# A change to a kernel

A Trainium2 kernel in raw Bass. Each change is traced through the code before it is run; then its result is given, and at the end why.

## The inputs

From the reference program:

~~~python
D_MODEL = 1024
BATCH = 1
SEQ = 1024
DEPTH = 2
PLE_DIM = 256
HEAD_DIM = 128
A_HEADS = D_MODEL // HEAD_DIM
A_WIDTH = A_HEADS * HEAD_DIM
B_HEADS = D_MODEL // HEAD_DIM
B_WIDTH = B_HEADS * HEAD_DIM
MIX_HEADS = A_HEADS + B_HEADS
EVEN_WIDTH = A_WIDTH + B_WIDTH
EVEN_IN = 3 * A_WIDTH + 3 * B_WIDTH + 2 * B_HEADS + EVEN_WIDTH
LRU_WIDTH = 2 * D_MODEL
LRU_BLOCKS = 16
LRU_BLOCK = LRU_WIDTH // LRU_BLOCKS
LRU_C = 8.0
CONV_WIDTH = 4
CHUNK = 64
N_EVEN = (DEPTH + 1) // 2
N_ODD = DEPTH // 2
EPS = 1e-6
kernel_name = "hybrid_hgrn2_gdn_rglru_trunk"
_drawn_inputs = setup_inputs
def setup_inputs(seed: int = 0) -> dict:
    key = jax.random.key(seed)
    ks = jax.random.split(key, 24)
    f32 = jnp.float32
    nrm = lambda k, shp: jax.random.normal(k, shp, f32)
    dt = jnp.exp(jax.random.uniform(ks[7], (N_EVEN, B_HEADS), f32,
                                    minval=float(np.log(1e-3)), maxval=float(np.log(1e-1))))
    a_base = jax.random.uniform(ks[18], (N_ODD, LRU_WIDTH), f32, minval=0.9, maxval=0.999)
    sig = a_base ** (1.0 / LRU_C)
    return {
        "x": nrm(ks[0], (BATCH, SEQ, D_MODEL)),
        "p": nrm(ks[1], (DEPTH, BATCH, SEQ, PLE_DIM)),
        "even_norm": 1.0 + 0.02 * nrm(ks[2], (N_EVEN, D_MODEL)),
        "even_w_in": nrm(ks[3], (N_EVEN, D_MODEL, EVEN_IN)) * D_MODEL ** -0.5,
        "hgrn_lb_logits": 0.5 * nrm(ks[4], (N_EVEN, A_WIDTH)),
        "gdn_conv_w": nrm(ks[5], (N_EVEN, CONV_WIDTH, 3 * B_WIDTH)) * CONV_WIDTH ** -0.5,
        "gdn_a_log": jnp.log(jax.random.uniform(ks[6], (N_EVEN, B_HEADS), f32, minval=1.0, maxval=16.0)),
        "gdn_dt_bias": dt + jnp.log(-jnp.expm1(-dt)),
        "even_head_norm": 1.0 + 0.02 * nrm(ks[8], (N_EVEN, EVEN_WIDTH)),
        "even_w_out": nrm(ks[9], (N_EVEN, EVEN_WIDTH, D_MODEL)) * EVEN_WIDTH ** -0.5,
        "odd_norm": 1.0 + 0.02 * nrm(ks[10], (N_ODD, D_MODEL)),
        "odd_w_in": nrm(ks[11], (N_ODD, D_MODEL, 2 * LRU_WIDTH)) * D_MODEL ** -0.5,
        "lru_conv_w": nrm(ks[12], (N_ODD, CONV_WIDTH, LRU_WIDTH)) * CONV_WIDTH ** -0.5,
        "lru_conv_b": 0.01 * nrm(ks[13], (N_ODD, LRU_WIDTH)),
        "lru_w_a": nrm(ks[14], (N_ODD, LRU_BLOCKS, LRU_BLOCK, LRU_BLOCK)) * LRU_BLOCK ** -0.5,
        "lru_b_a": 0.01 * nrm(ks[15], (N_ODD, LRU_WIDTH)),
        "lru_w_x": nrm(ks[16], (N_ODD, LRU_BLOCKS, LRU_BLOCK, LRU_BLOCK)) * LRU_BLOCK ** -0.5,
        "lru_b_x": 0.01 * nrm(ks[17], (N_ODD, LRU_WIDTH)),
        "lru_lambda": jnp.log(sig) - jnp.log1p(-sig),
        "odd_w_out": nrm(ks[19], (N_ODD, LRU_WIDTH, D_MODEL)) * LRU_WIDTH ** -0.5,
        "ple_norm": 1.0 + 0.02 * nrm(ks[20], (DEPTH, D_MODEL)),
        "ple_gate_w": nrm(ks[21], (DEPTH, D_MODEL, D_MODEL)) * D_MODEL ** -0.5,
        "ple_proj_w": nrm(ks[22], (DEPTH, PLE_DIM, D_MODEL)) * (0.5 * PLE_DIM ** -0.5),
        "final_norm": 1.0 + 0.02 * nrm(ks[23], (D_MODEL,)),
    }
def setup_inputs(seed=0):
    import zlib
    import numpy as np
    out = dict(_drawn_inputs(seed))
    spreads = {}
    factors = {'even_norm': 2.706,
     'even_head_norm': 5.336,
     'odd_norm': 6.074,
     'lru_b_a': 64.0,
     'lru_b_x': 45.023,
     'ple_norm': 64.0,
     'final_norm': 8.466,
     'lru_conv_b': 8.0}
    for name, (base, spread) in spreads.items():
        noise = np.random.default_rng([zlib.crc32(name.encode()), seed]).standard_normal(out[name].shape)
        drawn = base * np.exp(spread * noise) if base else spread * noise
        out[name] = jnp.asarray(drawn.astype(out[name].dtype))
    for name, factor in factors.items():
        out[name] = (out[name] * factor).astype(out[name].dtype)
    return out
~~~

## The kernel

This version passes the check below. Parts that the changes do not touch are left out, as marked.

~~~python
from contextlib import ExitStack
import concourse.bass as bass
from concourse import mybir
F32 = mybir.dt.float32
F32R = mybir.dt.float32r
U8 = mybir.dt.uint8
ACT = mybir.ActivationFunctionType
ALU = mybir.AluOpType
P = 128
HALF = 512
CHUNK = 128
LEVELS = 7
# ... lines 13 to 15 left out
class Step:
    def __init__(self, sem, per_turn):
        self.sem, self.per_turn = sem, per_turn
    def at(self, turn, n):
        return turn * self.per_turn + n
def after(eng, step, turn, n):
    eng.wait_ge(step.sem, step.at(turn, n))
def spread(pieces, weights):
    total, sums = sum(weights), [sum(weights[:n + 1]) for n in range(len(weights))]
    return [int(pieces * s / total + 0.5) for s in sums]
def build_trunk(nc, x_in, p_in, even_norm, even_w_in, lb_logits, gdn_conv_w, gdn_a_log, gdn_dt_bias,
# ... lines 27 to 29 left out
    _, T, D = x_in.shape
    KD = D // P
    NC = T // CHUNK
    HC = NC // 2
    HEADS = D // P
    BLOCKS = lru_w_a.shape[1]
    KP = p_in.shape[3] // P
# ... lines 37 to 39 left out
    with ExitStack() as ctx:
# ... lines 41 to 58 left out
        w1 = sb("w1", [P, T])
        w2 = sb("w2", [P, T])
# ... lines 61 to 74 left out
        work = [ctx.enter_context(nc.psum_tensor(f"work{i}", [P, HALF], F32)) for i in range(4)]
# ... lines 76 to 109 left out
        w_split = step("weights_split", 0)
        dense_ready = step("dense_ready", 0)
        taken = [step(f"dense_taken{n}", 0) for n in range(2)]
# ... lines 113 to 141 left out
        y_ready = [step("hgrn_y_ready", 1), step("gdn_y_ready", 1)]
# ... lines 143 to 182 left out
        l_y = [step(f"lru{u}_y_ready", 1) for u in range(2)]
# ... lines 184 to 195 left out
        f_kept = step("final_kept", 2 * NC)
# ... lines 197 to 277 stand in the diff
                assert self.point == len(self.upto) and self.at == len(self.pieces)
        block = ctx.enter_context(nc.Block())
        @block.sync
        def _(sp):
            def load_rows(src, slot, at):
                n = src.shape[0]
                sp.dma_start(w1[at:at + n, slot * P:(slot + 1) * P], src).then_inc(vec_in.sem, 16)
# ... lines 285 to 294 left out
            sp.dma_start(tiny[0:HEADS, 1:2], gdn_a_log.rearrange("a (h b) -> (a h) b", b=1)).then_inc(small_in.sem, 16)
            sp.dma_start(tiny[0:HEADS, 2:3], gdn_dt_bias.rearrange("a (h b) -> (a h) b", b=1)).then_inc(small_in.sem, 16)
            def load(src, before, width=P):
                if before is not None:
                    sp.wait_ge(w_split.sem, before)
                dst = w_stage[:, :] if len(src.shape) == 2 else w_stage[:, :].rearrange("p (k n) -> p k n", n=P)
                sp.dma_start(dst, src).then_inc(w_in.sem, 16)
# ... lines 302 to 304 left out
            sp.wait_ge(cleared.sem, 1)
# ... lines 306 to 311 left out
            def even_columns(u, n, head):
                return w_even[:, bass.ds(starts[u][n] + head * P, P)].rearrange("(k p) n -> p k n", p=P)
            def odd_columns(u, n, turn):
                at = n * BLOCKS * P + u * P
# ... lines 316 to 331 stand in the diff
                sp.dma_start(cv[:, 0:2, :].rearrange("p a b -> p (a b)").rearrange("p (c q) -> p c q", q=KP * P),
                             p_in[i, 0].rearrange("(c t) q -> t c q", t=P)).then_inc(p_loaded.sem, 16)
                for n in range(KP):
                    load(ple_proj_w[i][n * P:(n + 1) * P, :], place.split(n - 1))
                for n in range(KD):
                    load(ple_gate_w[i][:, n * P:(n + 1) * P].rearrange("(k p) n -> p k n", p=P), place.split(KP + n - 1))
            sp.wait_ge(y_ready[1].sem, HEADS)
            load_ple(0, PLE0)
            def load_gates(turn, u):
                sp.dma_start(w1[:, :].rearrange("p (a b) -> p a b", b=P)[:, 2 * u, :],
                             lru_w_a[0][bass.ds(turn * 2 + u, 1)].rearrange("g i j -> i (g j)")).then_inc(l_in[u].sem, 16)
                sp.dma_start(w1[:, :].rearrange("p (a b) -> p a b", b=P)[:, 2 * u + 1, :],
                             lru_w_x[0][bass.ds(turn * 2 + u, 1)].rearrange("g i j -> i (g j)")).then_inc(l_in[u].sem, 16)
            for n in range(ODD_N):
                load(odd_columns(0, n, 0), PRE_ODD.split(n - 1))
# ... lines 347 to 368 stand in the diff
            load_ple(1, PLE1)
            for c in range(NC):
                sp.wait_ge(f_kept.sem, 2 * c + 2)
                sp.dma_start(out[0, c * P:(c + 1) * P, :], (w1, w2)[c % 2][:, :]).then_inc(stored[c % 2].sem, 16)
            for n in range(2):
                sp.wait_ge(stored[n].sem, 16 * NC // 2)
        @block.gpsimd
        def _(pool):
            build = zb[:, :, :].rearrange("p a b -> p (a b)")[:, 0:(2 * LEVELS + 1) * P].rearrange("p (a b) -> p a b", b=P)
            count = [0]
            def link(ins):
                count[0] += 1
                ins.then_inc(made.sem, 1)
                pool.wait_ge(made.sem, count[0])
# ... lines 383 to 405 left out
            def split(slot, loaded, used):
                pool.wait_ge(w_in.sem, loaded)
                if used is not None:
                    pool.wait_ge(dense_ready.sem, used)
                pool.sem_inc(split_begun.sem, 1)
                pool.tensor_scalar(w_high[:, slot, :], w_stage[:, :], 1.0, 0.0, ALU.mult, ALU.add)\
                    .then_inc(w_split_high.sem, 1)
            def rest(slot, n):
# ... lines 414 to 469 stand in the diff
                    r = three(bank[:, :], w_high[:, slot, w], w_low[:, slot, w],
                              half(xh[:, k, :], h), half(xl[:, k, :], h), k == 0, k == KD - 1)
                else:
                    w = slice(n * P, (n + 1) * P)
                    r = three(bank[:, :], w_high[:, slot, w], w_low[:, slot, w],
                              half(yh[:, u, :], h), half(yl[:, u, :], h), True, True)
                if last:
                    r.then_inc(dense_ready.sem, 1)
# ... lines 478 to 493 left out
            for k in range(KD + 2):
# ... lines 495 to 502 left out
                if k == 1:
# ... lines 504 to 510 stand in the diff
            for k in range(KD):
# ... lines 512 to 514 left out
                              half(xh[:, k, :], h), half(xl[:, k, :], h), k == 0, k == KD - 1)
# ... lines 516 to 525 stand in the diff
                for c in range(NC):
                    at = 32 * i
# ... lines 528 to 536 left out
            def hgrn(turn, fill):
# ... lines 538 to 581 left out
            def gdn(turn, fill):
# ... lines 583 to 589 left out
                for i in range(2):
                    after(pe, b_rooted, turn, 2 * i + 2)
                    after(pe, b_rows, turn, 2)
                    at = 32 * i
# ... lines 594 to 640 left out
                for c in range(NC):
                    before = state[:, c % 2, :]
                    if c == 0:
                        after(pe, b_inv, turn, 4 * LEVELS - 2)
                    else:
                        after(pe, c_state, turn, c)
                        pe.matmul(work[0][:, 0:P], chunk(k_b, c), before, start=True, stop=True).then_inc(c_ks.sem, 1)
# ... lines 648 to 666 left out
            def lru(u, turn, fill):
                fill()
                after(pe, l_in[u], turn, 32)
                after(pe, l_conv[u], turn, TAPS)
                blocks = w1[:, :].rearrange("p (a b) -> p a b", b=P)
                for i in range(2):
                    for h in range(2):
                        r = pe.matmul(work[2 * i + h][:, :], blocks[:, 2 * u + i, :], half(cv[:, 0, :], h),
                                      start=True, stop=True)
# ... lines 676 to 693 stand in the diff
                for k in range(KP):
# ... lines 695 to 700 left out
                for k in range(KD):
                    norm_sum(n_norm, k)
# ... lines 703 to 710 stand in the diff
                        for h in range(2):
                            r = three(dense[2 * pair + h][:, :], w_high[:, slot, w], w_low[:, slot, w],
                                      half(yh[:, k, :], h), half(yl[:, k, :], h), k == 0, k == KP - 1)
                    r.then_inc(dense_ready.sem, 1)
                after(pe, norm_rooted, n_norm, 2)
                for n in range(KD + 2):
                    if n < KD:
# ... lines 718 to 724 stand in the diff
            for k in range(KD):
# ... lines 726 to 742 stand in the diff
            for c in range(NC):
# ... lines 744 to 749 left out
                    r.then_inc(f_turned.sem, 1)
# ... lines 751 to 774 stand in the diff
            def norm_root(n):
# ... lines 776 to 783 left out
            def norm(n, split=True):
                norm_root(n)
                if split:
                    for k in range(KD):
                        after(act, norm_scaled, n, k + 1)
                        act.activation(xh[:, k, :], (w1, w2)[k % 2][:, :], ACT.Copy).then_inc(norm_high.sem, 1)
# ... lines 790 to 817 left out
            act.wait_ge(dense_ready.sem, 1)
# ... lines 819 to 822 left out
            for h in range(2):
                act.activation(w1[0:HEADS, h * HALF:(h + 1) * HALF], dense[h][0:HEADS, :], ACT.Abs, bias=dt)\
                    .then_inc(row_step.sem, 1)
                act.activation(w2[0:HEADS, h * HALF:(h + 1) * HALF], dense[h][0:HEADS, :], ACT.Relu, bias=dt)\
                    .then_inc(row_step.sem if h == 0 else taken[0].sem, 1)
            act.wait_ge(row_step.sem, 5)
# ... lines 829 to 836 stand in the diff
                    .then_inc(row_cols.sem, 1)
# ... lines 838 to 850 left out
            def hgrn(turn, fill):
# ... lines 852 to 875 left out
            def gdn(turn, fill):
# ... lines 877 to 906 left out
                for l in range(LEVELS):
                    if l:
                        for h in range(2):
                            after(act, b_u, turn, 2 * l + h + 1)
                            act.activation(half(w2, h), work[2 * h][:, :], ACT.Copy).then_inc(b_ukept.sem, 1)
                        fill()
                    fill()
                for c in range(NC):
# ... lines 915 to 917 left out
                    act.activation(chunk(w2, c), work[1][:, 0:P], ACT.Copy).then_inc(c_vn.sem, 1)
                    fill()
                head_out(1, turn, q_b, raw[0])
                fill()
# ... lines 922 to 947 stand in the diff
                norm_root(n_norm)
                for k in range(KD):
                    keep(k)
                    after(act, norm_scaled, n_norm, k + 1)
                    act.activation(xh[:, k, :], (w1, w2)[k % 2][:, :], ACT.Copy).then_inc(norm_high.sem, 1)
# ... lines 953 to 959 stand in the diff
                        g = (w1, w2)[n % 2]
                        act.activation(half(g, 0), dense[2 * pair][:, :], ACT.Sigmoid).then_inc(p_gate.sem, 1)
                        act.activation(half(g, 1), dense[2 * pair + 1][:, :], ACT.Sigmoid).then_inc(taken[pair].sem, 1)
# ... lines 963 to 972 stand in the diff
                fill()
                for i in range(2):
                    after(act, l_gates[u], turn, i + 1)
                    for h in range(2):
                        act.activation(half(cv[:, 1 + i, :], h), work[2 * i + h][:, :], ACT.Sigmoid,
                                       bias=uc[:, 5 + i:6 + i]).then_inc(l_sig[u].sem, 1)
                after(act, l_sig[u], turn, 2)
                act.activation(za[:, u, :], za[:, u, :], ACT.Silu).then_inc(l_silu[u].sem, 1)
                fill()
                after(act, l_sig[u], turn, 2)
                act.activation(za[:, 2, :], cv[:, 1, :], ACT.Tanh, scale=uc[:, 8:9]).then_inc(l_exp[u].sem, 1)
# ... lines 984 to 1003 stand in the diff
                c = i // 2
# ... lines 1005 to 1007 left out
# ... lines 1008 to 1019 stand in the diff
# ... lines 1020 to 1106 left out
            def hgrn(turn, fill):
# ... lines 1108 to 1125 left out
                for l in range(LEVELS):
# ... lines 1127 to 1129 left out
                    done = 1 + 3 * l
# ... lines 1131 to 1144 left out
                for c in range(NC - 1):
                    if c % HC == 0:
                        after(dve, a_kv, turn, c // HC + 1)
                    kv, now = in_half(work[2 + c // HC], c), chunk(w2, c)
# ... lines 1149 to 1157 left out
            def gdn(turn, fill):
# ... lines 1159 to 1258 left out
                for c in range(NC):
# ... lines 1260 to 1271 left out
                                                     op0=ALU.mult, op1=ALU.add).then_inc(c_state.sem, 1)
# ... lines 1273 to 1286 stand in the diff
                        after(dve, p_high, i, 2 * k + h + 1)
                        dve.tensor_tensor(half(yl[:, k, :], h), work[2 * k + h][:, :],
# ... lines 1289 to 1296 stand in the diff
            ple(0, PLE0, 1)
            after(dve, p_added, 0, KD)
            norm(2)
            def lru(u, turn, fill):
# ... lines 1301 to 1324 left out
                    .then_inc(l_vec[u].sem, 1)
# ... lines 1326 to 1335 stand in the diff
                fill()
# ... lines 1337 to 1339 left out
                fill()
# ... lines 1341 to 1354 stand in the diff
            for k in range(KD):
# ... lines 1356 to 1361 left out
def kernel(**inputs):
# ... lines 1363 to 1368 left out
    for name in _INS:
        a = _np.ascontiguousarray(inputs[name])
        arrays[f"in_{name}_dram"] = a
        args.append(nc.dram_tensor(f"in_{name}_dram", a.shape, _mybir.dt.from_np(a.dtype), kind="ExternalInput").ap())
    shape = inputs["x"].shape
    args.append(nc.dram_tensor("out_0_dram", shape, _mybir.dt.from_np(_np.dtype("float32")), kind="ExternalOutput").ap())
# ... lines 1375 to 1377 left out
~~~

## The check

Each version is built for the chip and then run in the instruction-level simulator with its race detector on. The run must end, and the outputs must be finite and agree with the reference within bounds. A version can fail by a data race, a semaphore race, a deadlock, NaN or inf, wrong values, a read of memory that it has not written, or a refusal by the build. The simulator fills memory that was never written with NaN and refuses most reads of bytes that still belong to an earlier tile.

## Change 1, to the kernel above

~~~diff
--- before.py
+++ after.py
@@ -197,81 +197,128 @@
         stored = [step(f"output{n}_stored", 0) for n in range(2)]
         def proj(u, n):
             return [("P", u, i) for i in range(n)]
-        def outp(u):
-            return [("O", u, n) for n in range(KD)]
-        def turn_steps(n, first, last):
-            now, ahead = proj(1, n), [] if last else proj(0, n)
-            late = [] if first else [("V", 1, r) for r in range(KD)]
-            return [now[:n // 2] + late + now[n // 2:], ahead[:n // 2] + outp(0) + ahead[n // 2:]]
-        def n_steps(n, first=False, last=False):
-            return sum(len(w) for w in turn_steps(n, first, last))
-        def n_tiles(n, first=False, last=False):
-            return sum(kind == "P" or r == 0 for w in turn_steps(n, first, last) for kind, _, r in w)
+        def outp(u, kind="O"):
+            return [(kind, u, n) for n in range(KD)]
+        class DenseStep:
+            def __init__(self, what, pair, tile, nth):
+                self.what, self.pair, self.tile, self.nth = what, pair, tile, nth
+                self.pieces = 2 if what[0] in "OV" else 2 * KD
+        class Plan:
+            def __init__(self, pair, *windows):
+                self.steps, self.tiles, self.final, self.uses, self.windows = [], [], [], [0, 0], []
+                for window in windows:
+                    pieces = []
+                    for item in window:
+                        if isinstance(item, list):
+                            long = self.start(item[0], pair)
+                            pieces += [(long, k) for k in range(LEAD)]
+                            at = LEAD
+                            for what in item[1:]:
+                                short = self.start(what, 1 - pair)
+                                pieces += [(short, 0), (short, 1), (long, at)]
+                                self.complete(short)
+                                at += 1
+                            pieces += [(long, k) for k in range(at, long.pieces)]
+                            self.complete(long)
+                        else:
+                            only = self.start(item, pair)
+                            pieces += [(only, k) for k in range(only.pieces)]
+                            self.complete(only)
+                        pair = 1 - pair
+                    self.windows.append(pieces)
+                self.pair = pair
+            def start(self, what, pair):
+                kind, _, n = what
+                for _ in range(KP if kind == "J" and n == 0 else 1 if n == 0 or kind in "PG" else 0):
+                    self.tiles.append(what)
+                    self.final.append(0)
+                s = DenseStep(what, pair, len(self.tiles) - 1, self.uses[pair])
+                self.uses[pair] += 1
+                return s
+            def complete(self, s):
+                s.rank = len(self.steps)
+                self.steps.append(s)
+                for t in range(KP if s.what[0] == "J" else 1):
+                    self.final[s.tile - t] = s.rank
+        def before(*plans):
+            found, off = [], 0
+            for plan in reversed(plans):
+                off += len(plan.steps)
+                found += [f - off for f in reversed(plan.final)]
+            return found[1], found[0]
         class Place:
-            def __init__(self, step0, tile0, steps=0, tiles=0, turn=0):
-                self.step0, self.tile0, self.steps, self.tiles, self.turn = step0, tile0, steps, tiles, turn
-            def ready(self, local):
-                return self.turn * self.steps + (self.step0 + local + 1)
-            def pair(self, local):
-                return (self.step0 + local) % 2
-            def taken(self, local):
-                s = self.step0 + local
-                return self.turn * (self.steps // 2) + (s - s % 2) // 2 + 1
-            def split(self, local):
-                return self.turn * self.tiles + (self.tile0 + local + 1)
-            def slot(self, local):
-                return (self.tile0 + local) % 2
-        def tile_of(steps, local):
-            t = -1
-            for kind, _, n in steps[:local + 1]:
-                t += kind in "PG" or n == 0
-                t += kind == "J" and n == 1
-            return t
+            def __init__(self, plan, step0, tile0, use0, turn=0, looped=False, layer=None):
+                self.plan, self.step0, self.tile0, self.use0, self.turn = plan, step0, tile0, use0, turn
+                self.looped, self.layer = looped, layer
+            def ready(self, rank):
+                return self.turn * (len(self.plan.steps) if self.looped else 0) + (self.step0 + rank + 1)
+            def taken(self, s):
+                return self.turn * (self.plan.uses[s.pair] if self.looped else 0) + (self.use0[s.pair] + s.nth + 1)
+            def split(self, tile):
+                return self.turn * self.loop_tiles() + (self.tile0 + tile + 1)
+            def loop_tiles(self):
+                return len(self.plan.tiles) if self.looped else 0
+            def slot(self, tile):
+                return (self.tile0 + tile) % 2
+            def end(self):
+                p = self.plan
+                return (self.step0 + len(p.steps), self.tile0 + len(p.tiles),
+                        [self.use0[i] + p.uses[i] for i in range(2)])
         EVEN_N, ODD_N = 4, 2
         TURNS = BLOCKS // 2
-        def places(step0, tile0, n, count):
+        LEAD = 4
+        def turns_of(place, n, count, layer):
+            def windows(first, last):
+                now, ahead = proj(1, n), proj(0, n)
+                m = max(n - 2, 1)
+                return [now[:m] + [now[m] if first else [now[m]] + outp(1, "V")] + now[m + 1:],
+                        outp(0) if last else ahead[:m] + [[ahead[m]] + outp(0)] + ahead[m + 1:]]
+            first, loop, last = (Plan(place.plan.pair, *windows(f, l)) for f, l in ((True, False), (False, False), (False, True)))
+            assert first.pair == loop.pair == place.plan.pair and not len(loop.tiles) % 2
+            start = place.end()
+            after = Place(first, *start).end()
+            step0, tile0, use0 = (after[0] - len(loop.steps), after[1] - len(loop.tiles),
+                                  [after[2][i] - loop.uses[i] for i in range(2)])
             def at(turn):
-                return Place(step0 + n_steps(n, first=True) - n_steps(n), tile0 + n_tiles(n, first=True) - n_tiles(n),
-                             n_steps(n), n_tiles(n), turn)
-            def of_turn(turn):
-                return Place(step0, tile0, n_steps(n), n_tiles(n), 0) if isinstance(turn, int) and turn == 0 else at(turn)
-            last = at(count - 1)
-            last.step0 += n_steps(n, last=True)
-            last.tile0 += n_tiles(n, last=True)
-            return of_turn, last
-        PRE_EVEN = Place(0, 0)
-        EVEN, EVEN_TAIL = places(1 + EVEN_N, 1 + EVEN_N, EVEN_N, HEADS)
-        after_even = (EVEN_TAIL.ready(KD - 1), EVEN_TAIL.split(0))
+                if isinstance(turn, int) and turn == 0:
+                    return Place(first, *start, layer=layer)
+                if isinstance(turn, int):
+                    k = turn
+                    return Place(last, step0 + k * len(loop.steps), tile0 + k * len(loop.tiles),
+                                 [use0[i] + k * loop.uses[i] for i in range(2)], layer=layer)
+                return Place(loop, step0, tile0, use0, turn, looped=True, layer=layer)
+            tail = Place(Plan(last.pair, outp(1)), *at(count - 1).end(), layer=layer)
+            return at, tail, (first, loop, last)
+        PRE_EVEN = Place(Plan(0, [("R", 0, 0)] + proj(0, EVEN_N)), 0, 0, [0, 0], layer="even")
+        EVEN, EVEN_TAIL, EVEN_PLANS = turns_of(PRE_EVEN, EVEN_N, HEADS, "even")
+        def behind(place, steps, layer=None):
+            return Place(Plan(place.plan.pair, steps), *place.end(), layer=layer)
         PLE_STEPS = [("J", 0, n) for n in range(KD)] + [("G", 0, n) for n in range(KD)]
-        PLE_TILES = KD + KP
-        PLE0 = Place(*after_even)
-        after_ple0 = (after_even[0] + 2 * KD, after_even[1] + PLE_TILES)
-        PRE_ODD = Place(*after_ple0)
-        ODD, ODD_TAIL = places(after_ple0[0] + ODD_N, after_ple0[1] + ODD_N, ODD_N, TURNS)
-        PLE1 = Place(ODD_TAIL.ready(KD - 1), ODD_TAIL.split(0))
+        PLE0 = behind(EVEN_TAIL, PLE_STEPS)
+        PRE_ODD = behind(PLE0, proj(0, ODD_N), "odd")
+        ODD, ODD_TAIL, ODD_PLANS = turns_of(PRE_ODD, ODD_N, TURNS, "odd")
+        PLE1 = behind(ODD_TAIL, PLE_STEPS)
         def turns(eng, count, body):
-            body(0, True, False)
+            body(0)
             with eng.Fori(1, count - 1) as turn:
-                body(turn, False, False)
-            body(count - 1, False, True)
+                body(turn)
+            body(count - 1)
         FILLS_A = [24] + [4.3] * 13
-        FILLS_B = [20, 6, 16, 3, 2] + [0.6] * 13 + [1] * 15 + [3, 3, 4]
-        FILLS_L = [9, 5, 5, 5, 4, 4]
+        FILLS_B = [18, 6, 14, 3, 3] + [0.8] * 13 + [1] * 15 + [3, 3, 5]
+        FILLS_L = [14, 4, 6, 3, 3, 3, 3, 3, 3, 6]
         class Filler:
-            def __init__(self, window, local0, place, steps, points, piece, done):
-                self.pieces = [(i, k) for i, s in enumerate(window) for k in range(2 * KD if s[0] == "P" else 2)]
-                self.upto = spread(len(self.pieces), points)
+            def __init__(self, place, window, weights, piece, done):
+                self.pieces = place.plan.windows[window]
+                self.upto = spread(len(self.pieces), weights)
                 self.at = self.point = 0
-                self.window, self.local0, self.place, self.steps = window, local0, place, steps
-                self.piece, self.done = piece, done
+                self.place, self.piece, self.done = place, piece, done
             def __call__(self):
                 while self.at < self.upto[self.point]:
-                    i, k = self.pieces[self.at]
-                    last = k == (2 * KD - 1 if self.window[i][0] == "P" else 1)
+                    s, k = self.pieces[self.at]
                     if self.piece:
-                        self.piece(self.window[i], self.local0 + i, k, last, self.place, self.steps)
-                    if self.done and last:
-                        self.done(self.window[i], self.local0 + i, self.place)
+                        self.piece(s, k, self.place)
+                    if self.done and k == s.pieces - 1:
+                        self.done(s, self.place)
                     self.at += 1
                 self.point += 1
             def finish(self):
@@ -316,16 +363,14 @@
                 return odd_w_in[0][:, bass.ds(at + turn * (2 * P), P)].rearrange("(k p) n -> p k n", p=P)
             for n in range(EVEN_N):
                 load(even_columns(0, n, 0), 1 + n)
-            def even_turn(turn, first, last):
-                place, tile = EVEN(turn), 0
-                for kind, u, n in sum(turn_steps(EVEN_N, first, last), []):
+            def even_turn(turn):
+                place = EVEN(turn)
+                for t, (kind, u, n) in enumerate(place.plan.tiles):
                     if kind == "P":
-                        load(even_columns(u, n, turn + 1 if u == 0 else turn), place.split(tile - 1))
-                        tile += 1
-                    elif n == 0:
+                        load(even_columns(u, n, turn + 1 if u == 0 else turn), place.split(t - 1))
+                    else:
                         load(even_w_out[0][bass.ds(turn * P + (AW - P if kind == "V" else 0), P), :],
-                             place.split(tile - 1))
-                        tile += 1
+                             place.split(t - 1))
             turns(sp, HEADS, even_turn)
             load(even_w_out[0][AW + (HEADS - 1) * P:AW + HEADS * P, :], EVEN_TAIL.split(-1))
             def load_ple(i, place):
@@ -347,22 +392,19 @@
             after(sp, norm_low, 2, KD)
             for u in range(2):
                 load_gates(0, u)
-            def odd_turn(turn, first, last):
-                place, tile = ODD(turn), 0
-                for kind, u, n in sum(turn_steps(ODD_N, first, last), []):
+            def odd_turn(turn):
+                place = ODD(turn)
+                for t, (kind, u, n) in enumerate(place.plan.tiles):
                     if kind == "P":
-                        load(odd_columns(u, n, turn + 1 if u == 0 else turn), place.split(tile - 1))
-                        tile += 1
-                    elif n == 0:
-                        load(odd_w_out[0][bass.ds(turn * (2 * P) - (P if kind == "V" else 0), P), :],
-                             place.split(tile - 1))
-                        tile += 1
-                        if kind == "V":
-                            after(sp, l_y[1], turn, 0)
-                            load_gates(turn, 1)
-                        elif not last:
-                            after(sp, l_y[0], turn, 1)
-                            load_gates(turn + 1, 0)
+                        load(odd_columns(u, n, turn + 1 if u == 0 else turn), place.split(t - 1))
+                        continue
+                    load(odd_w_out[0][bass.ds(turn * (2 * P) - (P if kind == "V" else 0), P), :], place.split(t - 1))
+                    if kind == "V":
+                        after(sp, l_y[1], turn, 0)
+                        load_gates(turn, 1)
+                    elif not (isinstance(turn, int) and turn == TURNS - 1):
+                        after(sp, l_y[0], turn, 1)
+                        load_gates(turn + 1, 0)
             turns(sp, TURNS, odd_turn)
             load(odd_w_out[0][(BLOCKS - 1) * P:BLOCKS * P, :], ODD_TAIL.split(-1))
             sp.wait_ge(l_y[1].sem, TURNS)
@@ -414,56 +456,51 @@
                 pool.wait_ge(w_split_high.sem, n)
                 pool.tensor_tensor(w_low[:, slot, :], w_stage[:, :], w_high[:, slot, :].bitcast(F32),
                                    ALU.subtract).then_inc(w_split.sem, 1)
-            def tile(place, local, used):
-                slot = place.slot(local)
-                n = place.split(local)
-                split(slot, place.turn * (16 * place.tiles) + 16 * (place.tile0 + local + 2), used)
-                rest(slot, n)
+            def tile(place, t, used):
+                slot = place.slot(t)
+                split(slot, place.turn * (16 * place.loop_tiles()) + 16 * (place.tile0 + t + 2), used)
+                rest(slot, place.split(t))
+            def tiles(place, *plans):
+                back, final = before(*plans), place.plan.final
+                for t in range(len(final)):
+                    tile(place, t, place.ready(final[t - 2] if t >= 2 else back[t]))
             tile(PRE_EVEN, 0, None)
             tile(PRE_EVEN, 1, None)
             for n in range(1, EVEN_N):
                 tile(PRE_EVEN, 1 + n, n)
-            def turn_tiles(place, n_cols, first, last):
-                steps = sum(turn_steps(n_cols, first, last), [])
-                final = [max(i for i in range(len(steps)) if tile_of(steps, i) == t)
-                         for t in range(tile_of(steps, len(steps) - 1) + 1)]
-                for t in range(len(final)):
-                    tile(place, t, place.ready(final[t - 2] if t >= 2 else t - 2))
-            turns(pool, HEADS, lambda turn, first, last: turn_tiles(EVEN(turn), EVEN_N, first, last))
-            tile(EVEN_TAIL, 0, EVEN_TAIL.ready(-KD - 1))
-            def ple_tiles(place):
-                for n in range(KP + KD):
-                    if n < KP:
-                        used = place.ready((-9, -1)[n])
-                    elif n < 2 * KP:
-                        used = place.ready(KD - 1)
-                    else:
-                        used = place.ready(KD + n - 2 * KP)
-                    tile(place, n, used)
-            ple_tiles(PLE0)
-            for n in range(ODD_N):
-                tile(PRE_ODD, n, PRE_ODD.ready(n - 2))
-            turns(pool, TURNS, lambda turn, first, last: turn_tiles(ODD(turn), ODD_N, first, last))
-            tile(ODD_TAIL, 0, ODD_TAIL.ready(-KD - 1))
-            ple_tiles(PLE1)
+            def all_tiles(pre, count, at, plans, tail):
+                first, loop, last = plans
+                assert before(first) == before(loop)
+                turns(pool, count, lambda turn: tiles(at(turn), pre if isinstance(turn, int) and turn == 0 else loop))
+                tiles(tail, last)
+            all_tiles(PRE_EVEN.plan, HEADS, EVEN, EVEN_PLANS, EVEN_TAIL)
+            tiles(PLE0, EVEN_PLANS[2], EVEN_TAIL.plan)
+            tiles(PRE_ODD, PLE0.plan)
+            all_tiles(PRE_ODD.plan, TURNS, ODD, ODD_PLANS, ODD_TAIL)
+            tiles(PLE1, ODD_PLANS[2], ODD_TAIL.plan)
         @block.tensor
         def _(pe):
             def three(out_, wh, wl, xh_, xl_, first, last):
                 pe.matmul(out_, wh, xh_, start=first, stop=False)
                 pe.matmul(out_, wh, xl_, start=False, stop=False)
                 return pe.matmul(out_, wl, xh_, start=False, stop=last)
-            def piece(what, local, n_piece, last, place, steps):
-                kind, u, n = what
+            turn_now = [0]
+            def free(s, place):
+                if isinstance(place.turn, int) and place.taken(s) < 2:
+                    return
+                pe.wait_ge(taken[s.pair].sem, place.taken(s) - 1)
+            def piece(s, n_piece, place):
+                kind, u, n = s.what
                 k, h = divmod(n_piece, 2)
-                pair = place.pair(local)
-                slot = place.slot(tile_of(steps, local))
+                pair, slot = s.pair, place.slot(s.tile)
+                last = n_piece == s.pieces - 1
                 if n_piece == 0:
-                    pe.wait_ge(w_split.sem, place.split(tile_of(steps, local)))
-                    if not (isinstance(place.turn, int) and place.taken(local) < 2):
-                        pe.wait_ge(taken[pair].sem, place.taken(local) - 1)
+                    pe.wait_ge(w_split.sem, place.split(s.tile))
+                    free(s, place)
                     if kind in "OV" and n == 0:
-                        y = y_ready if place.steps == n_steps(EVEN_N) else l_y
-                        after(pe, y[u], place.turn, 0 if kind == "V" else 1)
+                        y = y_ready if place.layer == "even" else l_y
+                        now = turn_now[0]
+                        pe.wait_ge(y[u].sem, now if kind == "V" else now + 1)
                 bank = dense[2 * pair + h]
                 if kind in "PG":
                     w = slice(k * P, (k + 1) * P)
@@ -504,7 +541,7 @@
                     pe.wait_ge(vec_kept.sem, 1)
                 if k >= 2:
                     norm_sum(0, k - 2)
-            first = [("P", 0, 0)] + proj(0, EVEN_N)
+            pre = PRE_EVEN.plan.steps
             pe.wait_ge(w_split.sem, 1)
             for h in range(2):
                 pe.wait_ge(x_kept[h].sem, KD)
@@ -516,10 +553,10 @@
                 if k == KD - 1:
                     r.then_inc(dense_ready.sem, 1)
                 for h in range(2):
-                    piece(first[1], 1, 2 * k + h, k == KD - 1 and h == 1, PRE_EVEN, first)
-            for n in range(1, EVEN_N):
+                    piece(pre[1], 2 * k + h, PRE_EVEN)
+            for s in pre[2:]:
                 for k in range(2 * KD):
-                    piece(first[1 + n], 1 + n, k, k == 2 * KD - 1, PRE_EVEN, first)
+                    piece(s, k, PRE_EVEN)
             pe.wait_ge(row_vec.sem, 5)
             after(pe, norm_rooted, 0, 2)
             for i in range(2):
@@ -676,18 +713,16 @@
                     r.then_inc(l_gates[u].sem, 1)
                 for _ in FILLS_L[1:]:
                     fill()
-            def even_turn(turn, first, last):
-                place = EVEN(turn)
-                w = turn_steps(EVEN_N, first, last)
-                steps = sum(w, [])
-                f = Filler(w[0], 0, place, steps, FILLS_A, piece, None)
+            def even_turn(turn):
+                turn_now[0] = turn
+                f = Filler(EVEN(turn), 0, FILLS_A, piece, None)
                 hgrn(turn, f)
                 f.finish()
-                f = Filler(w[1], len(w[0]), place, steps, FILLS_B, piece, None)
+                f = Filler(EVEN(turn), 1, FILLS_B, piece, None)
                 gdn(turn, f)
                 f.finish()
             turns(pe, HEADS, even_turn)
-            Filler(outp(1), 0, EVEN_TAIL, outp(1), [1], piece, None)()
+            Filler(EVEN_TAIL, 0, [1], piece, None)()
             def ple(i, place, n_norm):
                 pe.wait_ge(p_loaded.sem, 16 * (i + 1))
                 src = cv[:, 0:2, :].rearrange("p a b -> p (a b)").rearrange("p (c q) -> p c q", q=KP * P)
@@ -703,8 +738,9 @@
                 pe.wait_ge(w_split.sem, place.split(KP - 1))
                 after(pe, p_low, i, 4)
                 for n in range(KD):
-                    pair = place.pair(n)
-                    pe.wait_ge(taken[pair].sem, place.taken(n) - 1)
+                    s = place.plan.steps[n]
+                    pair = s.pair
+                    free(s, place)
                     for k in range(KP):
                         slot = place.slot(k)
                         w = slice(n * P, (n + 1) * P)
@@ -718,7 +754,7 @@
                         for k in range(2 * KD):
                             if n == 0 and k % 2 == 0:
                                 after(pe, norm_low, n_norm, k // 2 + 1)
-                            piece(("G", 0, n), KD + n, k, k == 2 * KD - 1, place, PLE_STEPS)
+                            piece(place.plan.steps[KD + n], k, place)
                     if n >= 2:
                         norm_sum(n_norm + 1, n - 2)
             ple(0, PLE0, 1)
@@ -726,17 +762,15 @@
                 after(pe, norm_low, 2, k + 1)
                 for n in range(ODD_N):
                     for h in range(2):
-                        piece(("P", 0, n), n, 2 * k + h, k == KD - 1 and h == 1, PRE_ODD, proj(0, ODD_N))
-            def odd_turn(turn, first, last):
-                place = ODD(turn)
-                w = turn_steps(ODD_N, first, last)
-                steps = sum(w, [])
-                f = Filler(w[0], 0, place, steps, FILLS_L, piece, None)
-                lru(0, turn, f)
-                f = Filler(w[1], len(w[0]), place, steps, FILLS_L, piece, None)
-                lru(1, turn, f)
+                        piece(PRE_ODD.plan.steps[n], 2 * k + h, PRE_ODD)
+            def odd_turn(turn):
+                turn_now[0] = turn
+                for u in range(2):
+                    f = Filler(ODD(turn), u, FILLS_L, piece, None)
+                    lru(u, turn, f)
+                    f.finish()
             turns(pe, TURNS, odd_turn)
-            Filler(outp(1), 0, ODD_TAIL, outp(1), [1], piece, None)()
+            Filler(ODD_TAIL, 0, [1], piece, None)()
             ple(1, PLE1, 3)
             after(pe, f_scaled, 0, KD)
             after(pe, norm_rooted, 4, 2)
@@ -751,24 +785,24 @@
         @block.scalar
         def _(act):
             eps = tiny[:, 0:1]
-            def evac(what, local, place):
-                kind, u, n = what
+            turn_now = [0]
+            def evac(s, place):
+                kind, u, n = s.what
                 if kind != "P":
                     return
-                pair = place.pair(local)
-                odd = place.steps == n_steps(ODD_N) or place is PRE_ODD
+                pair, odd = s.pair, place.layer == "odd"
                 if odd:
                     dst = raw[u] if n == 0 else za[:, u, :]
                 elif u == 0:
                     dst = za[:, n, :]
                 else:
                     dst = raw[n] if n < 3 else zg[:, :]
-                act.wait_ge(dense_ready.sem, place.ready(local))
-                if place.steps == n_steps(EVEN_N) and u == 0 and n == 0:
-                    after(act, y_ready[0], place.turn, 1)
-                if place.steps == n_steps(EVEN_N) and u == 1 and n == 0 and not (
-                        isinstance(place.turn, int) and place.turn == 0):
-                    after(act, y_ready[1], place.turn, 0)
+                act.wait_ge(dense_ready.sem, place.ready(s.rank))
+                if n == 0 and not odd and place is not PRE_EVEN:
+                    if u == 0:
+                        act.wait_ge(y_ready[0].sem, turn_now[0] + 1)
+                    elif not (isinstance(turn_now[0], int) and turn_now[0] == 0):
+                        act.wait_ge(y_ready[1].sem, turn_now[0])
                 act.activation(half(dst, 0), dense[2 * pair][:, :], ACT.Copy)\
                     .then_inc((lz_ready if odd else z_ready)[u].sem, 1)
                 act.activation(half(dst, 1), dense[2 * pair + 1][:, :], ACT.Copy).then_inc(taken[pair].sem, 1)
@@ -829,8 +863,8 @@
             act.activation(w1[0:HEADS, :], w1[0:HEADS, :], ACT.Exp, scale=-1.0).then_inc(row_step.sem, 1)
             act.wait_ge(row_step.sem, 6)
             act.activation(w1[0:HEADS, :], w1[0:HEADS, :], ACT.Ln, bias=1.0).then_inc(row_step.sem, 1)
-            for n in range(EVEN_N):
-                evac(("P", 0, n), 1 + n, PRE_EVEN)
+            for s in PRE_EVEN.plan.steps[1:]:
+                evac(s, PRE_EVEN)
             for i in range(2):
                 act.wait_ge(row_turned.sem, i + 1)
                 act.activation(gcols[:, i, :, :].rearrange("p c h -> p (c h)"), work[i][:, 0:NC * HEADS], ACT.Copy)\
@@ -922,26 +956,25 @@
                 round_y(1, turn, q_b, o_scaled[1], y_high[1])
                 fill()
                 fill()
-            def even_turn(turn, first, last):
-                place = EVEN(turn)
-                w = turn_steps(EVEN_N, first, last)
-                steps = sum(w, [])
-                hgrn(turn, Filler(w[0], 0, place, steps, FILLS_A, None, evac))
-                gdn(turn, Filler(w[1], len(w[0]), place, steps, FILLS_B, None, evac))
+            def even_turn(turn):
+                turn_now[0] = turn
+                hgrn(turn, Filler(EVEN(turn), 0, FILLS_A, None, evac))
+                gdn(turn, Filler(EVEN(turn), 1, FILLS_B, None, evac))
             def wide(t, n):
                 a = t[:, :]
                 return bass.AP(a.tensor, a.offset, [list(a.ap[0]), [0, n], [1, P]])
             turns(act, HEADS, even_turn)
-            def ple(i, place, n_norm):
+            def ple(i, tail, place, n_norm):
                 for k in range(KD):
-                    act.wait_ge(taken[place.pair(k - KD)].sem, place.taken(k - KD))
+                    row = tail.plan.steps[k]
+                    act.wait_ge(taken[row.pair].sem, tail.taken(row))
                     square(n_norm, k)
                     if k == 1:
                         for j in range(2 * KP):
                             after(act, p_turned, i, j + 1)
                             act.activation(half(yh[:, j // 2, :], j % 2), work[j][:, :], ACT.Copy).then_inc(p_high.sem, 1)
                 def keep(n):
-                    pair = place.pair(n)
+                    pair = place.plan.steps[n].pair
                     act.wait_ge(dense_ready.sem, place.ready(n))
                     act.activation(half(tiles8[n], 0), dense[2 * pair][:, :], ACT.Copy).then_inc(p_proj.sem, 1)
                     act.activation(half(tiles8[n], 1), dense[2 * pair + 1][:, :], ACT.Copy).then_inc(taken[pair].sem, 1)
@@ -953,7 +986,7 @@
                 for n in range(KD + 1):
                     if n < KD:
                         local = KD + n
-                        pair = place.pair(local)
+                        pair = place.plan.steps[local].pair
                         act.wait_ge(dense_ready.sem, place.ready(local))
                         if n >= 2:
                             after(act, p_added, i, n - 1)
@@ -963,10 +996,10 @@
                     if n:
                         after(act, p_added, i, n)
                         square(n_norm + 1, n - 1)
-            ple(0, PLE0, 1)
+            ple(0, EVEN_TAIL, PLE0, 1)
             norm(2)
-            for n in range(ODD_N):
-                evac(("P", 0, n), n, PRE_ODD)
+            for s in PRE_ODD.plan.steps:
+                evac(s, PRE_ODD)
             def lru(u, turn, fill):
                 uc = unit_cols[:, u, :]
                 after(act, lz_ready[u], turn, 2)
@@ -984,20 +1017,19 @@
                 after(act, l_exp[u], turn, 1)
                 act.activation(cv[:, 1, :], cv[:, 1, :], ACT.Exp, scale=uc[:, 7:8]).then_inc(l_exp[u].sem, 1)
                 fill()
+                fill()
                 after(act, l_vec[u], turn, 2)
                 act.activation(za[:, 2, :], za[:, 2, :], ACT.Sqrt).then_inc(l_root[u].sem, 1)
-                fill()
+                for _ in range(4):
+                    fill()
                 round_y(u, turn, za[:, 3, :], l_vec[u], l_high[u])
                 fill()
                 fill()
-            def odd_turn(turn, first, last):
-                place = ODD(turn)
-                w = turn_steps(ODD_N, first, last)
-                steps = sum(w, [])
-                lru(0, turn, Filler(w[0], 0, place, steps, FILLS_L, None, evac))
-                lru(1, turn, Filler(w[1], len(w[0]), place, steps, FILLS_L, None, evac))
+            def odd_turn(turn):
+                for u in range(2):
+                    lru(u, turn, Filler(ODD(turn), u, FILLS_L, None, evac))
             turns(act, TURNS, odd_turn)
-            ple(1, PLE1, 3)
+            ple(1, ODD_TAIL, PLE1, 3)
             norm(4, split=False)
             after(act, f_scaled, 0, KD)
             for i in range(2 * NC):
@@ -1008,12 +1040,12 @@
                 act.activation(half((w1, w2)[c % 2], i % 2), work[i % 4][:, :], ACT.Copy).then_inc(f_kept.sem, 1)
         @block.vector
         def _(dve):
-            def evac(what, local, place):
-                kind, u, n = what
+            def evac(s, place):
+                kind, u, n = s.what
                 if kind not in "OV":
                     return
-                pair = place.pair(local)
-                dve.wait_ge(dense_ready.sem, place.ready(local))
+                pair = s.pair
+                dve.wait_ge(dense_ready.sem, place.ready(s.rank))
                 dve.tensor_tensor(half(x[:, n, :], 0), dense[2 * pair][:, :], half(x[:, n, :], 0), ALU.add)
                 dve.tensor_tensor(half(x[:, n, :], 1), dense[2 * pair + 1][:, :], half(x[:, n, :], 1), ALU.add)\
                     .then_inc(taken[pair].sem, 1)
@@ -1273,14 +1305,11 @@
                     fill()
                 head_out(1, turn, q_b, raw[0], zg[:, :], uc[:, 12:13], fill)
                 fill()
-            def even_turn(turn, first, last):
-                place = EVEN(turn)
-                w = turn_steps(EVEN_N, first, last)
-                steps = sum(w, [])
-                hgrn(turn, Filler(w[0], 0, place, steps, FILLS_A, None, evac))
-                gdn(turn, Filler(w[1], len(w[0]), place, steps, FILLS_B, None, evac))
+            def even_turn(turn):
+                hgrn(turn, Filler(EVEN(turn), 0, FILLS_A, None, evac))
+                gdn(turn, Filler(EVEN(turn), 1, FILLS_B, None, evac))
             turns(dve, HEADS, even_turn)
-            Filler(outp(1), 0, EVEN_TAIL, outp(1), [1], None, evac)()
+            Filler(EVEN_TAIL, 0, [1], None, evac)()
             def ple(i, place, n_norm):
                 for k in range(KP):
                     for h in range(2):
@@ -1289,8 +1318,8 @@
                                           half(yh[:, k, :].bitcast(F32), h), ALU.subtract).then_inc(p_low.sem, 1)
                 norm(n_norm)
                 for n in range(KD):
-                    g, local = (w1, w2)[n % 2][:, :], KD + n
-                    dve.wait_ge(taken[place.pair(local)].sem, place.taken(local))
+                    g, s = (w1, w2)[n % 2][:, :], place.plan.steps[KD + n]
+                    dve.wait_ge(taken[s.pair].sem, place.taken(s))
                     dve.tensor_tensor(g, tiles8[n], g, ALU.mult).then_inc(p_prod.sem, 1)
                     after(dve, p_prod, i, n + 1)
                     dve.tensor_tensor(x[:, n, :], x[:, n, :], g, ALU.add).then_inc(p_added.sem, 1)
@@ -1326,10 +1355,13 @@
                 fill()
                 after(dve, l_sig[u], turn, 4)
                 dve.tensor_tensor(gx, gx, xc, ALU.mult).then_inc(l_vec[u].sem, 1)
+                fill()
+                fill()
                 after(dve, l_root[u], turn, 1)
                 dve.memset(th[:, 0:1], 1.0).then_inc(l_vec[u].sem, 1)
                 after(dve, l_vec[u], turn, 4)
                 dve.tensor_tensor(gx, gx, th, ALU.mult).then_inc(l_vec[u].sem, 1)
+                fill()
                 after(dve, l_vec[u], turn, 5)
                 dve.tensor_tensor_scan(out=h_t, data0=a, data1=gx, initial=0.0, op0=ALU.mult, op1=ALU.add)\
                     .then_inc(l_vec[u].sem, 1)
@@ -1341,14 +1373,11 @@
                 after(dve, l_high[u], turn, 1)
                 dve.tensor_tensor(yl[:, u, :], h_t, yh[:, u, :].bitcast(F32), ALU.subtract).then_inc(l_y[u].sem, 1)
                 fill()
-            def odd_turn(turn, first, last):
-                place = ODD(turn)
-                w = turn_steps(ODD_N, first, last)
-                steps = sum(w, [])
-                lru(0, turn, Filler(w[0], 0, place, steps, FILLS_L, None, evac))
-                lru(1, turn, Filler(w[1], len(w[0]), place, steps, FILLS_L, None, evac))
+            def odd_turn(turn):
+                for u in range(2):
+                    lru(u, turn, Filler(ODD(turn), u, FILLS_L, None, evac))
             turns(dve, TURNS, odd_turn)
-            Filler(outp(1), 0, ODD_TAIL, outp(1), [1], None, evac)()
+            Filler(ODD_TAIL, 0, [1], None, evac)()
             ple(1, PLE1, 3)
             after(dve, p_added, 1, KD)
             norm_start(4)
~~~

### Trace

1. Hunks in order.
 - Planning: `turn_steps`/`places` become `DenseStep`, `Plan`, `before`, `Place`, `turns_of`. These move dense pairs, `w_high`/`w_low` slots, and the counts of `dense_ready`, `taken`, `w_split`. `FILLS_B` is reweighted. `FILLS_L` grows from 6 to 10 entries.
 - SP: loads walk `place.plan.tiles`.
 - Pool: `tiles` waits on `place.ready(final[...])`.
 - PE: `free`, `piece`, `turn_now`, and fillers with `finish()`, now in the odd turns too.
 - ACT: `evac` uses `s.rank` and `layer`; `ple` takes `tail`; `lru` gains fills.
 - DVE: `evac(s, place)`; `ple` reads the plan; `lru` gains fills.

2. Pairs. `PRE_EVEN` has 5 steps from pair 0: R0, P1, P0, P1, P0, so it ends at pair 1. A loop turn has 4+4 items and returns to 1. `last` has 4+8, the tail 8, PLE 16, `PRE_ODD` 2. All are even, so the assertion on `.pair` holds. Loop tiles are 8+1+1=10 (even layer) and 4+1+1=6 (odd layer), so slot parity is constant.

3. Ranks. A nested window issues the long step's 4 lead pieces, then for each short its 2 pieces and one long piece, 4+8=12, then pieces 12 to 15. `complete(short)` takes its rank before the long step does. PE increments `dense_ready` at each step's last piece in that same order. Is a slot overwritten while the long step still reads it? Tile t+2 waits on `final[t]`, the long step's rank, which closes it.

4. Turn borders. Even `before(loop)`: the last tiles are O, then P3. Ranks from the end are O7 −3, P2 −2, P3 −1, giving (−3, −1). `first` has the same second window, so the assertion passes. Odd: P1 −1 and O7 −2, equal again. `at(k)` for the last turn gives `after + (k-1)*len`, and the loop runs k−1 trips, so the counts meet. The even tail's `back[0]` is P3 at rank 11 of 20, or −9, equal to the old `-KD - 1`.

5. `y` waits. V waits for `now`, O for `now + 1`. The tails keep `turn_now` at count−1, giving HEADS and TURNS as before. ACT's `y_ready` waits have the old values, with `PRE_EVEN` excluded by name. Does `layer` reach the tails? Yes, `tail = Place(..., layer=layer)`.

6. PLE. The J step adds KP=2 tiles and `complete` sets both finals. ACT's `tail.plan.steps[k]` with `tail.taken(row)` names the eight tail rows, the old `k - KD`. This place holds.

7. Even fills. `FILLS_A` stays at 14. `FILLS_B` was 5+13+15+3=36 and still is. The number of `fill()` calls there is untouched.

8. Odd fills. Each engine must call `fill()` as often as `FILLS_L` has entries, now 10.
 - PE: `fill()` plus `for _ in FILLS_L[1:]` is 1+9=10, and `finish()` asserts it.
 - ACT: formerly one at the start, one after Silu, one after Exp, one after Sqrt, and two after `round_y`, 6 in all. Now 1+1+2+4+2=10.
 - DVE: printed calls were the one before `after(dve, l_sig[u], turn, 4)`, two following the scan, and the final one, 4 in all. The rest are in left-out lines. The diff adds two after `gx*xc` and one before the scan, 3 in all.

9. How many did DVE make before? More than 6 would index past `self.upto[self.point]` while building, so at most 6. Was the sixth needed? On the old last turn window 1 was `outp(0)`, 16 pieces. Weights 9,5,5,5,4,4 gave `upto` 5 = int(16·28/32+0.5)=14, so row 7 (pieces 14, 15) completed only in the sixth call. Without it `taken` would have fallen short and row 7 been unadded. The passing code therefore made exactly 6 and the new code makes 9, unless an unseen line itself iterates over `FILLS_L`; nothing printed on DVE does. DVE never calls `finish()`, so no assertion reports the shortfall.

10. Does the tenth point carry a DVE duty? A nested odd window has 16+16+16=48 pieces, and the weights sum to 14+4+6+18+6=48. So `upto` is 14, 18, 24, 27, 30, 33, 36, 39, 42, 48. P0 takes indices 0–15 and the lead 16–19. Short n takes 20+3n and 21+3n, so row 7's last piece is index 42. The ninth call stops with `at` = 42, having processed 0–41. The `done` of row 7 is at index 42 and is skipped. DVE emits neither the add into `x[:, 7, :]` nor its `.then_inc(taken[pair].sem, 1)`.

11. First effect. Turn 0, window 0 has no V, only 32 pieces, and DVE has nothing to do. Turn 0, window 1: P(0,0) on pair 1, P(0,1) on pair 0, and rows O0–O7 all on pair 1. PE issues all eight, the last begun at its ninth fill, after row 6 is taken, and completed at its tenth. DVE takes rows 0–6 only.

12. Turn 1, window 0 starts on PE with `fill()`, whose first piece is P(1,0) on pair 1. `free` waits for `taken[1]` ≥ `place.taken(s) - 1`, which includes row 7 of turn 0, and is one short. PE stops before the gate matmuls of `lru(0, 1)`. ACT then waits at `after(act, l_gates[u], turn, i + 1)`, so `l_sig` does not rise. DVE waits on `l_exp`, which ACT raises only behind that wait, and its new window reaches its first V only at index 21, whose dense step PE has not issued. A later V cannot supply the missing increment, because PE is ahead of all of them in the cycle.

13. Nesting itself: PE's O(n+1) waits for DVE's take of O(n) on the same pair. With matched call points each wait is for an earlier take, so nesting alone gives no cycle in the printed lines.

14. Weighing. The plan arithmetic, slots and `y` waits hold. The certain fault is the nine DVE calls against ten points: row 7 is never taken, and PE is forecast to stop at the start of odd turn 1 with ACT and DVE behind it. No output is reached, so wrong values would not be met first. The remaining doubt is the left-out DVE lines of `lru`.

Verdict before the run: it deadlocks (chance of passing: 10 in 100).

### Result

The version deadlocked.

~~~text
DeadlockException: Deadlock detected!
simulate(): machine quiescent with 45 timeline(s) still parked — deadlock:
  core 0 I-5257: parked on SemWait { wait: SyncWait { sync_type: semaphore, id: 119, ant_name: Some("dense_taken1"), wait_mode: sem_ge_reg, wait_value: None, wait_reg: Some("PE_tmp_5254") }, receive_overhead_ns: 29 }
  core 0 I-5274: p
~~~

## Trying a fix

Steps 9 to 12 found it. The first parked timeline, I-5257, waits on `dense_taken1` through `PE_tmp_5254`: the pair-1 wait of step 12, in a looped turn. The second entry is cut. DVE's `lru` needs a tenth `fill()`; placed last, it delays no recurrence work.

~~~diff
--- before.py
+++ after.py
@@ -1374,4 +1374,5 @@
                 dve.tensor_tensor(yl[:, u, :], h_t, yh[:, u, :].bitcast(F32), ALU.subtract).then_inc(l_y[u].sem, 1)
                 fill()
+                fill()
             def odd_turn(turn):
                 for u in range(2):
~~~

The tenth call brings DVE from piece 42 to piece 48, so row 7 gets its add and its increment of `taken[1]`. PE's ten calls need nothing later from DVE to issue that row, and `l_y` is already raised, so no new cycle is seen. The risk is the count: six old calls are inferred from left-out lines, and an eleventh call would fail while building. A race in the nested windows may also have been hidden. Chance of passing: 86 in 100.

The patched version passed the check.

The run confirms that a tenth DVE call cures the fault; it was not run on a chip. It settles the count that the try inferred from left-out lines. From turn 1 on, the last call in `lru(0, ...)` waits for the dense step of its row 7 before `lru(1, ...)` starts. ACT and DVE still call no `finish()`, in even and odd turns alike; a guard there is another place to mend.

## Why change 1 failed

The deciding rule comes from the code: `Filler` moves on only when called, so an engine never emits a duty whose piece lies past the last `fill()` it makes, and one call more than the list has entries fails while building. Here the last duty, row 7, lies in the tenth entry. Before the change six calls met six entries; only a surplus call would have failed on DVE while building. A chip would hang too, since nothing emitted can supply the increment before that wait; the Trainium skill's "Debugging Trainium Hangs" names unsatisfiable semaphore waits as a cause.

The trace in hindsight. The forecast before change 1 was right, by the right cause. Steps 8 to 10 decided it, and step 12 named the wait that the message shows. Step 9 inferred two DVE calls in left-out lines. The patched version settles ten as the count: with nine, row 7 is skipped, and an eleventh would index past `self.upto`. It also bears out steps 4, 5 and 13: the plan arithmetic, the `y` waits and the nesting pass unchanged in the simulator. Where DVE and ACT parked in turn 1 (step 12) is likely only.

To carry over. When a schedule list shared by several engines changes length, count the calls that consume it on each engine, see that they reach that engine's last duty, and check that a shortfall is asserted on every engine; here only PE called `finish()`.
